# A change to a kernel

A Trainium2 kernel in Tile. Each change is traced through the code before it is run; then its result is given, and at the end why.

## The inputs

From the reference program:

~~~python
D_MODEL = 1024
BATCH = 1
SEQ = 2048
DEPTH = 1
DEC_BATCH = 8
DEC_SEQ = 4
PAST_LEN = 16384
PAGE_SIZE = 128
MIX_WIDTH = D_MODEL
DN_WIDTH = MIX_WIDTH // 2
DN_HEADS = 4
DN_HEAD_DIM = DN_WIDTH // DN_HEADS
GLA_WIDTH = MIX_WIDTH - DN_WIDTH
GLA_HEADS = 4
GLA_HEAD_DIM = GLA_WIDTH // GLA_HEADS
GLA_GATE_RANK = 16
GLA_GATE_NORM = 16.0
CONV_WIDTH = 4
DN_CHUNK = 64
GLA_CHUNK = 16
D_FF = 4 * D_MODEL
EPS = 1e-6
IN_SIZES = (3 * DN_WIDTH, DN_WIDTH, DN_HEADS, DN_HEADS, GLA_WIDTH, GLA_WIDTH, GLA_WIDTH, GLA_WIDTH, GLA_GATE_RANK)
IN_COLS = 3 * DN_WIDTH + DN_WIDTH + 2 * DN_HEADS + 4 * GLA_WIDTH + GLA_GATE_RANK
kernel_name = "hymba_gdn_gla_adaln_step"
_drawn_inputs = setup_inputs
def setup_inputs(seed: int = 0) -> dict:
    key = jax.random.key(seed)
    ks = jax.random.split(key, 24)
    nrm = jax.random.normal
    dt = jnp.exp(jax.random.uniform(ks[10], (DEPTH, DN_HEADS)) * (math.log(0.1) - math.log(0.001)) + math.log(0.001))
    return {
        "x_prompt": nrm(ks[0], (BATCH, SEQ, D_MODEL), jnp.float32),
        "x_sample": nrm(ks[1], (DEC_BATCH, DEC_SEQ, D_MODEL), jnp.float32),
        "state_dn_conv": nrm(ks[2], (DEPTH, DEC_BATCH, CONV_WIDTH - 1, 3 * DN_WIDTH), jnp.float32),
        "state_dn": 0.5 * nrm(ks[3], (DEPTH, DEC_BATCH, DN_HEADS, DN_HEAD_DIM, DN_HEAD_DIM), jnp.float32),
        "state_gla": 0.5 * nrm(ks[4], (DEPTH, DEC_BATCH, GLA_HEADS, GLA_HEAD_DIM, GLA_HEAD_DIM), jnp.float32),
        "c_prompt": nrm(ks[5], (BATCH, D_MODEL), jnp.float32),
        "c_sample": nrm(ks[6], (DEC_BATCH, D_MODEL), jnp.float32),
        "w_ada": 0.5 * D_MODEL ** -0.5 * nrm(ks[7], (DEPTH, D_MODEL, 6 * D_MODEL), jnp.float32),
        "b_ada": 0.01 * nrm(ks[8], (DEPTH, 6 * D_MODEL), jnp.float32),
        "w_norm1": 1.0 + 0.02 * nrm(ks[9], (DEPTH, D_MODEL), jnp.float32),
        "w_in": D_MODEL ** -0.5 * nrm(ks[11], (DEPTH, D_MODEL, IN_COLS), jnp.float32),
        "w_conv": CONV_WIDTH ** -0.5 * nrm(ks[12], (DEPTH, CONV_WIDTH, 3 * DN_WIDTH), jnp.float32),
        "dn_a_log": jnp.log(jax.random.uniform(ks[13], (DEPTH, DN_HEADS), jnp.float32, 1.0, 16.0)),
        "dn_dt_bias": dt + jnp.log(-jnp.expm1(-dt)),
        "w_dn_norm": 1.0 + 0.02 * nrm(ks[14], (DEPTH, DN_HEAD_DIM), jnp.float32),
        "w_gla_g2": GLA_GATE_RANK ** -0.5 * nrm(ks[15], (DEPTH, GLA_GATE_RANK, GLA_WIDTH), jnp.float32),
        "b_gla_g": 0.1 * nrm(ks[16], (DEPTH, GLA_WIDTH), jnp.float32),
        "w_gla_norm": 1.0 + 0.02 * nrm(ks[17], (DEPTH, GLA_HEAD_DIM), jnp.float32),
        "w_o": MIX_WIDTH ** -0.5 * nrm(ks[18], (DEPTH, MIX_WIDTH, D_MODEL), jnp.float32),
        "w_norm2": 1.0 + 0.02 * nrm(ks[19], (DEPTH, D_MODEL), jnp.float32),
        "w_up": D_MODEL ** -0.5 * nrm(ks[20], (DEPTH, D_MODEL, D_FF), jnp.float32),
        "w_down": D_FF ** -0.5 * nrm(ks[21], (DEPTH, D_FF, D_MODEL), jnp.float32),
        "w_norm_f": 1.0 + 0.02 * nrm(ks[22], (D_MODEL,), jnp.float32),
    }
def setup_inputs(seed=0):
    import zlib
    import numpy as np
    out = dict(_drawn_inputs(seed))
    spreads = {}
    factors = {'w_dn_norm': 8.0, 'w_gla_norm': 8.0, 'w_norm2': 6.025, 'w_norm_f': 2.813}
    for name, (base, spread) in spreads.items():
        noise = np.random.default_rng([zlib.crc32(name.encode()), seed]).standard_normal(out[name].shape)
        drawn = base * np.exp(spread * noise) if base else spread * noise
        out[name] = __import__('jax').numpy.asarray(drawn.astype(out[name].dtype))
    for name, factor in factors.items():
        out[name] = (out[name] * factor).astype(out[name].dtype)
    return out
~~~

## The kernel

This version passes the check below. Parts that the changes do not touch are left out, as marked.

~~~python
from contextlib import ExitStack
import numpy as np
import concourse.bass as bass
import concourse.tile as tile
from concourse import mybir
from concourse._compat import with_exitstack
F32 = mybir.dt.float32
F32R = mybir.dt.float32r
BF16 = mybir.dt.bfloat16
I32 = mybir.dt.int32
AF = mybir.ActivationFunctionType
ALU = mybir.AluOpType
ADD, SUB, MUL, MAX, MIN = ALU.add, ALU.subtract, ALU.mult, ALU.max, ALU.min
P = 128
D = 1024
# ... lines 16 to 19 left out
OFF = [32, 0, 0, 0]
TG = [544, 512, 512, 512]
# ... lines 22 to 24 left out
def _consts():
    i = np.arange(P)
    f = {}
    f["ident"] = np.eye(P)
    f["ones"] = np.ones((P, P))
    f["triu"] = (i[:, None] <= i[None, :]) * 1.0
    s = np.zeros((P, 32))
    j = np.arange(32)
    same = (j[:, None] // 4 == j[None, :] // 4)
    tri_s = np.zeros((P, 32)); tri_s[:32] = same & (j[:, None] <= j[None, :])
    same_s = np.zeros((P, 32)); same_s[:32] = same
    seq_s = np.zeros((P, 8)); seq_s[:32] = (j[:, None] // 4 == np.arange(8)[None, :])
# ... lines 37 to 43 stand in the diff
    b["onesb"] = np.ones((P, P))
    b["ma"] = np.where(i[:, None] <= i[None, :], 0.0, -1e30)
    b["mb"] = np.where(i[:, None] > i[None, :], 0.0, 1e30)
    e = np.zeros((P, 16))
    for k in (0, 32, 64):
        e[k:k + 16] = np.eye(16)
    b["sel"] = e
    r = np.ones((P, 544))
# ... lines 52 to 54 left out
    def pack(d, at):
        o = 0
        for k, v in d.items():
            at[k] = (o, v.shape[1])
            o += v.shape[1]
        return np.concatenate(list(d.values()), axis=1).astype(np.float32)
# ... lines 61 to 63 left out
def tile_trunk(ctx: ExitStack, tc: tile.TileContext, a: dict):
    nc = tc.nc
    V, S, G, T, Y = nc.vector, nc.scalar, nc.gpsimd, nc.tensor, nc.sync
    const = ctx.enter_context(tc.tile_pool(name="const", bufs=1))
    wp = ctx.enter_context(tc.tile_pool(name="wp", bufs=2))
# ... lines 69 to 74 left out
    def cps():
        return pp.tile([P, 512], F32, name="cps", bufs=3)
    hp = ctx.enter_context(tc.tile_pool(name="hp", bufs=4))
    stage = ctx.enter_context(ExitStack())
# ... lines 79 to 84 stand in the diff
    G.dma_start(out=cb, in_=a["cb"])
    def c32(k):
        o, n = NC32[k]
        return cf[:, o:o + n]
    def cbf(k):
        o, n = NCB[k]
        return cb[:, o:o + n]
# ... lines 92 to 105 stand in the diff
    dnp = load("dn_par", [P, 8])
    whn = load("w_hn", [P, 2])
    bg = load("b_gla", [P, 4])
    cst = load("st_conv", [P, 12, 8, 3])
    def sigm(x):
        V.tensor_scalar(out=x, in0=x, scalar1=1e18, scalar2=None, op0=MIN)
        S.activation(out=x, in_=x, func=AF.Ln, bias=1.0)
        S.activation(out=x, in_=x, func=AF.Exp, scale=-1.0)
    cs = const.tile([P, 8, 32], F32, name="cs")
    S.activation(out=cs, in_=cT, func=AF.Exp, scale=-1.0)
    sigm(cs)
    V.tensor_tensor(out=cs, in0=cs, in1=cT, op=MUL)
    modT = const.tile([P, 48, 9], F32, name="modT")
    def ada(cb, wt):
        ps = cps()
        for hf in range(2):
            w = wt[hf]
            Y.dma_start(out=w, in_=a["w_ada"][hf * 512:hf * 512 + 512, cb * 512:cb * 512 + 512].rearrange("(k p) c -> p k c", p=P))
# ... lines 124 to 126 left out
        V.tensor_copy(out=ms, in_=ps)
        pt = cps()
        for j in range(4):
            T.matmul(pt[:, 32 * j:32 * j + 32], lhsT=ms[:, j * P:(j + 1) * P], rhs=c32("id32"), start=True, stop=True)
        V.tensor_tensor(out=modT[:, 4 * cb:4 * cb + 4, :], in0=pt[:, 0:128].rearrange("p (j r) -> p j r", j=4)[:, :, 0:9],
                        in1=bada[:, 4 * cb:4 * cb + 4].unsqueeze(2).broadcast_to([P, 4, 9]), op=ADD)
    def mid_tiles():
        return [mp.tile([P, 4, 512], F32, name=t) for t in ("vt", "Um")]
    def mod_scale(t, v0, k, f0, f1):
        V.scalar_tensor_tensor(out=t[:, f0:f1, :], in0=modT[:, v0 + f0:v0 + f1, :], scalar=1.0,
                               in1=wn[:, k, f0:f1].unsqueeze(2).broadcast_to([P, f1 - f0, 9]), op0=ADD, op1=MUL)
    def split(src, n=1024, nk=8):
        raw = wp.tile([P, 1088], F32, name="raw")
        Y.dma_start(out=raw[:, 0:n], in_=src)
        hi = wp.tile([P, 1088], F32R, name="wh")[:, 0:n]
        lo = wp.tile([P, 1088], F32R, name="wl")[:, 0:n]
        S.copy(out=hi, in_=raw[:, 0:n])
        G.tensor_tensor(out=lo, in0=raw[:, 0:n], in1=hi.bitcast(F32), op=SUB)
        return hi.rearrange("p (k c) -> p k c", k=nk), lo.rearrange("p (k c) -> p k c", k=nk)
    def prod(ps, w, x, ks, xs):
        n = len(ks)
        for i, (kw, kx) in enumerate(zip(ks, xs)):
# ... lines 149 to 151 left out
    def proj(g, blk, h):
        w = split(a["w_in"][blk])
        out = []
        for c0, c1 in BLK[g]:
            ps = gps()
# ... lines 157 to 170 stand in the diff
        for c0, c1 in BLK[g]:
# ... lines 172 to 191 stand in the diff
            Y.dma_start(out=xs, in_=a["xT0"][:, :, 0:32])
            e = sp.tile([P, 512], F32, name="t2", bufs=3)[:, 0:256].rearrange("p (k t) -> p k t", k=8)
            S.activation(out=e, in_=xs, func=AF.Square)
            for n in (4, 2):
# ... lines 196 to 203 stand in the diff
        lo = hp.tile([P, 8, 544], F32R, name="hb")
        if g == 0:
            wt = [hp.tile([P, 8, 544], F32, name="hb").rearrange("p k t -> p (k t)") for _ in range(2)]
            wt = [[w[:, i * 2048:i * 2048 + 2048].rearrange("p (k c) -> p k c", k=4) for i in range(2)] for w in wt]
            ada(0, wt[0])
            ada(2, wt[1])
        rb = sq_end(g, acc)
        for q in range(2):
# ... lines 212 to 217 stand in the diff
                xt = sp.tile([P, 512], F32, name="t2", bufs=3)
                xv = xt[:, 0:128].rearrange("p (k t) -> p k t", k=4)
                x4 = xt[:, 0:128].rearrange("p (k b t) -> p k b t", k=4, b=8)
                V.tensor_tensor(out=xv, in0=xs[:, ks, :], in1=rb[:, 0:32].unsqueeze(1).broadcast_to([P, 4, 32]), op=MUL)
                V.tensor_tensor(out=x4, in0=x4, in1=a1[:, ks, 1:9].unsqueeze(3).broadcast_to([P, 4, 8, 4]), op=MUL)
                V.tensor_tensor(out=x4, in0=x4, in1=modT[:, ks, 1:9].unsqueeze(3).broadcast_to([P, 4, 8, 4]), op=ADD)
                V.tensor_copy(out=hi[:, ks, 0:32], in_=xv)
                V.tensor_tensor(out=lo[:, ks, 0:32], in0=xv, in1=hi[:, ks, 0:32].bitcast(F32), op=SUB)
            for k in range(4 * q, 4 * q + 4):
                xt = sp.tile([P, 512], F32, name="t2", bufs=3)
                V.scalar_tensor_tensor(out=xt, in0=xq[q][:, k % 4, :], scalar=a1[:, k, 0:1], in1=rb[:, off:tg], op0=MUL, op1=MUL)
                S.activation(out=hi[:, k, off:tg], in_=xt, func=AF.Identity, bias=modT[:, k, 0:1])
                V.scalar_tensor_tensor(out=lo[:, k, off:tg], in0=xt, scalar=modT[:, k, 0:1],
                                       in1=hi[:, k, off:tg].bitcast(F32), op0=ADD, op1=SUB)
        return hi, lo
    def ts_tiles(g):
        v = mp.tile([P, 4, 256], F32, name="v", bufs=2)
# ... lines 235 to 238 left out
            sms = sp.tile([32, 16], F32, name="gsms")
        return v, sm, vs, sms
    def proj_ts(g, which, h, dst, q):
# ... lines 242 to 248 stand in the diff
            for kk in range(4):
                for i, (hh, w) in enumerate(((0, wh), (0, wl), (1, wh))):
                    T.matmul(ps, lhsT=h[hh][:, 4 * q + kk, c0:c0 + P], rhs=w[:, kk, :],
                             start=(kk == 0 and i == 0), stop=(kk == 3 and i == 2))
            vd, sd = (vs, sms[:, 0:nsm]) if n < 0 else (v[:, n, :], sm[:, n, 0:nsm])
            pv, pd = (ps[0:32, 0:256], ps[0:32, 256:nco]) if n < 0 else (ps[:, 0:256], ps[:, 256:nco])
# ... lines 255 to 257 left out
            else:
                V.tensor_tensor(out=vd, in0=vd, in1=pv, op=ADD)
                V.tensor_tensor(out=sd, in0=sd, in1=pd, op=ADD)
    post, late = [], []
    def flush():
        now = late[:]
        late.clear()
        for f in now:
            f()
    def step(gemm, after=None):
# ... lines 268 to 270 left out
        flush()
# ... lines 272 to 277 left out
    GC = [0, 544, 1056, 1568]
    def gate(g, ct, h, blk):
        for ps, c0, c1 in proj(g, blk, h):
            e = sp.tile([P, 512], F32, name="e", bufs=3)[:, 0:c1 - c0]
            S.activation(out=e, in_=ps, func=AF.Exp, scale=-1.0)
            sigm(e)
            V.tensor_tensor(out=e, in0=ps, in1=e, op=MUL)
            Y.dma_start(out=zscr[ct, :, GC[g] + c0:GC[g] + c1], in_=e)
    def head_out(pso, r, sc, dst, dn, alloc=None):
        nt = sc.shape[-1]
        small = r < P
        on = sp.tile([32, 1, P], F32, name="rrs", bufs=1) if small else sp.tile([P, 4, P], F32, name="on", bufs=1)
        V.tensor_tensor(out=on[0:r, 0:nt], in0=pso, in1=sc.unsqueeze(2).broadcast_to([r, nt, P]), op=MUL)
        def rest():
            pt = (alloc or mps)()
            for n in range(nt):
                T.transpose(out=pt[:, n * r:(n + 1) * r], in_=on[0:r, n, :], identity=ident[0:r, 0:r])
            oc = sp.tile([P, 32], F32, name="ocs", bufs=1) if small else sp.tile([P, 512], F32, name="oc", bufs=1)
            S.activation(out=oc[:, 0:nt * r], in_=pt[:, 0:nt * r], func=AF.Copy, scale=whn[:, dn:dn + 1])
            Y.dma_start(out=dst, in_=oc if len(dst.shape) == 2 else oc.rearrange(N4, s=r))
        late.append(rest)
    def row_sumsq(src, r, nt, acc):
        j = sp.tile([P, P], BF16, name="junk")
        for n in range(nt):
# ... lines 302 to 310 stand in the diff
    wg2 = sp.tile([P, 512], F32, name="oc", bufs=1)[0:16]
    Y.dma_start(out=wg2, in_=a["w_g2"])
    G.memset(g2s.bitcast(F32), 0.0)
    V.tensor_copy(out=g2s[0:16], in_=wg2)
    V.tensor_copy(out=g2s[32:48], in_=wg2)
# ... lines 316 to 321 stand in the diff
        for src, nt, r, c in todo:
            ps = mps()
            for n in range(nt):
                T.transpose(out=ps[0:16, n * r:(n + 1) * r], in_=src[:, n, :] if nt == 4 else src, identity=ident[0:r, 0:r])
# ... lines 326 to 328 left out
            V.tensor_tensor(out=ggT[32:48, c:c + w], in0=ps[0:16, 0:w], in1=ggT[0:16, c:c + w].bitcast(F32), op=SUB)
    B3 = "p (b s) -> p b s"
    N4 = "p (n s) -> p n s"
    def gla_pre(g, hd):
        off, tg = OFF[g], TG[g]
        B = sp.tile([P, 544], F32, name="gB", bufs=1)
        for c0, c1 in BLK[g]:
            ps = mps()[:, 0:c1 - c0]
            T.matmul(ps, lhsT=g2s[:, hd * P:(hd + 1) * P], rhs=ggT[:, c0:c1], start=True, stop=True)
            e = sp.tile([P, 512], F32, name="e", bufs=3)[:, 0:c1 - c0]
            S.activation(out=e, in_=ps, func=AF.Abs, bias=bg[:, hd:hd + 1])
# ... lines 340 to 346 stand in the diff
        Bb = Bp.rearrange(B3, s=32)
        Bm = Bb[:, :, 15]
        Bl = Bp.rearrange(N4, s=P)[:, :, 127]
        arg = sp.tile([P, 512], F32, name="e", bufs=3)
        V.tensor_tensor(out=arg.rearrange(B3, s=32), in0=Bb, in1=Bm.unsqueeze(2).broadcast_to([P, 16, 32]), op=SUB)
        Kd = sp.tile([P, 512], F32, name="gK")
        S.activation(out=Kd, in_=arg, func=AF.Exp, scale=-1.0 / 16)
        Qm = sp.tile([P, 512], F32, name="gQ")
        S.activation(out=Qm, in_=arg, func=AF.Exp, scale=1.0 / 16)
# ... lines 356 to 361 left out
        for I in range(1, 4):
            V.tensor_tensor(out=ex[:, :, o:o + I], in0=Bm4[:, :, I:I + 1].broadcast_to([P, 4, I]), in1=Bm4[:, :, 0:I], op=SUB)
            o += I
        V.tensor_tensor(out=el.rearrange("p (n i) -> p n i", i=4), in0=Bl.unsqueeze(2).broadcast_to([P, 4, 4]), in1=Bm4, op=SUB)
        S.activation(out=ex, in_=ex, func=AF.Exp, scale=1.0 / 16)
        S.activation(out=el, in_=el, func=AF.Exp, scale=1.0 / 16)
        S.activation(out=eq, in_=Bm, func=AF.Exp, scale=1.0 / 16)
        S.activation(out=eb, in_=Bl, func=AF.Exp, scale=1.0 / 16)
# ... lines 370 to 375 left out
        off, Kd, kqs = OFF[g], pre[0], pre[6]
        for ps, c0, c1 in proj(g, (hd // 2) * 6 + hd % 2, h):
# ... lines 378 to 382 left out
        off, Qm, kqs = OFF[g], pre[1], pre[6]
        for ps, c0, c1 in proj(g, (hd // 2) * 6 + 2 + hd % 2, h):
# ... lines 385 to 389 left out
    def gla_mix(g, hd, pre, v, vs):
        off = OFF[g]
        Kd, Qm, ex, el, eq, eb, kqs = pre
        lq = mp.tile([P, 2, 512], F32, name="NL", bufs=2)
        kl, qd = lq[:, 0], lq[:, 1]
        V.tensor_tensor(out=kl.rearrange(B3, s=32), in0=Kd.rearrange(B3, s=32),
                        in1=el.unsqueeze(2).broadcast_to([P, 16, 32]), op=MUL)
        V.tensor_tensor(out=qd.rearrange(B3, s=32), in0=Qm.rearrange(B3, s=32),
                        in1=eq.unsqueeze(2).broadcast_to([P, 16, 32]), op=MUL)
# ... lines 399 to 401 left out
        for I in range(1, 4):
            V.tensor_tensor(out=ko[:, :, o:o + I, :], in0=K4[:, :, 0:I, :],
                            in1=ex[:, :, o:o + I].unsqueeze(3).broadcast_to([P, 4, I, 32]), op=MUL)
            o += I
        K3 = Kd.rearrange(N4, s=P)
        Q3 = Qm.rearrange(N4, s=P)
        ps = mps()
        for n in range(4):
# ... lines 410 to 417 stand in the diff
            for n in range(4):
                T.matmul(pa[i0:i0 + 32, n, i0:i0 + 32], lhsT=K3[:, n, i0:i0 + 32], rhs=Q3[:, n, i0:i0 + 32],
                         start=True, stop=True)
# ... lines 421 to 426 left out
        for I in range(4):
            i0, i1 = 32 * I, 32 * I + 32
            V.copy_predicated(out=at[0:i1, :, i0:i1], mask=tmask[0:i1, i0:i1].unsqueeze(1).broadcast_to([i1, 4, 32]),
                              data=pa[0:i1, :, i0:i1])
        po = mps().rearrange(N4, s=P)
        hh = hd % 2
        for n in range(4):
            vv = v[:, n, hh * P:(hh + 1) * P]
# ... lines 435 to 437 left out
            T.matmul(po[:, n, :], lhsT=at[:, n, :], rhs=vv, start=(St is None), stop=True)
# ... lines 439 to 443 left out
            else:
                V.scalar_tensor_tensor(out=St, in0=St, scalar=eb[:, n:n + 1], in1=pS, op0=MUL, op1=ADD)
# ... lines 446 to 449 left out
        head_out(po, P, ro, oscr[4 + hd, :, GC[g] + off:GC[g] + off + 512], 1)
        if g == 0:
            tasks.append(lambda: gla_sample(hd, kqs, kqs[:, 2], vs[:, hh * P:(hh + 1) * P]))
        if g == NG - 1:
            Y.dma_start(out=a["o_gla_p"][hd], in_=Sg[hd])
    def sample_tile(hd):
        t = mp.tile([P, 16, P], F32, name=("vt", "Um")[hd % 2])
        return t[:, 0:8], t[0:32, 8:16]
# ... lines 458 to 464 stand in the diff
                T.matmul(ps[:, b, :], lhsT=km[:, q * 4 + b, :], rhs=u, start=True, stop=True)
            V.tensor_tensor(out=S0[:, q * 4:q * 4 + 4, :], in0=S0[:, q * 4:q * 4 + 4, :], in1=ps, op=ADD)
        Y.dma_start(out=out_ap, in_=S0)
    def gla_sample(hd, kqs, Bs, vv):
# ... lines 469 to 471 left out
        S.activation(out=qs, in_=Bs, func=AF.Exp, scale=1.0 / 16)
        S.activation(out=ks, in_=Bs, func=AF.Exp, scale=-1.0 / 16)
        V.scalar_tensor_tensor(out=qs, in0=qs, scalar=SCALE, in1=kqs[:, 1], op0=MUL, op1=MUL)
        V.tensor_tensor(out=ks, in0=ks, in1=kqs[:, 0], op=MUL)
# ... lines 476 to 478 left out
        V.tensor_tensor(out=kl.rearrange(b4, s=4), in0=B4[:, :, 3:4].broadcast_to([P, 8, 4]), in1=B4, op=SUB)
        S.activation(out=kl, in_=kl, func=AF.Exp, scale=1.0 / 16)
        V.tensor_tensor(out=kl, in0=kl, in1=kqs[:, 0], op=MUL)
        S.activation(out=db, in_=B4[:, :, 3], func=AF.Exp, scale=1.0 / 16)
        S0, km = sample_tile(hd)
        Y.dma_start(out=S0, in_=a["st_gla"][:, hd])
        ps = cps()
        for b in range(8):
            T.matmul(ps[:, b * 4:b * 4 + 4], lhsT=S0[:, b, :], rhs=qs[:, b * 4:b * 4 + 4], start=True, stop=True)
        oi = sp.tile([P, 32], F32, name="ois", bufs=1)
        V.tensor_copy(out=oi, in_=ps[:, 0:32])
# ... lines 490 to 492 left out
        at = sp.tile([32, 32], F32, name="ats", bufs=1)
        V.tensor_tensor(out=at, in0=ps[0:32, 0:32], in1=c32("tri_s")[0:32], op=MUL)
        kd = sp.tile([32, P], F32, name="kds", bufs=1)
        V.tensor_copy(out=kd, in_=ps[0:32, P:2 * P])
# ... lines 497 to 506 left out
    S.activation(out=negA, in_=dnp[:, 0:4], func=AF.Exp)
    V.tensor_scalar(out=negA, in0=negA, scalar1=-1.0, scalar2=None, op0=MUL)
# ... lines 509 to 516 left out
        V.tensor_tensor(out=x, in0=av, in1=dnp[0:r, 4:8].unsqueeze(2).broadcast_to([r, 4, nt]), op=ADD)
        S.activation(out=e, in_=x, func=AF.Abs)
        S.activation(out=e, in_=e, func=AF.Exp, scale=-1.0)
        S.activation(out=e, in_=e, func=AF.Ln, bias=1.0)
        V.scalar_tensor_tensor(out=e, in0=x, scalar=0.0, in1=e, op0=MAX, op1=ADD)
        V.tensor_tensor(out=gd, in0=e, in1=negA[0:r].unsqueeze(2).broadcast_to([r, 4, nt]), op=MUL)
        S.activation(out=be, in_=bv, func=AF.Exp, scale=-1.0)
        V.tensor_scalar(out=be, in0=be, scalar1=1.0, scalar2=None, op0=ADD)
        V.reciprocal(out=be, in_=be)
    def dn_decay(g, d, sm, sms):
# ... lines 527 to 540 left out
        S.activation(out=eG, in_=ps[:, 0:16], func=AF.Exp)
        S.activation(out=eL, in_=pl[:, 0:16], func=AF.Exp)
        V.tensor_copy(out=Gc, in_=ps[:, 0:16])
        V.tensor_tensor(out=kc, in0=pl[:, 0:16], in1=Gc, op=SUB)
        S.activation(out=kc, in_=kc, func=AF.Exp)
        r1 = sp.tile([16, P], F32, name="gr1", bufs=1)
        V.tensor_copy(out=G3[0:16], in_=pr_[0:16, 0:P])
        V.tensor_tensor(out=r1, in0=pr_[0:16, 0:P], in1=G3[0:16], op=SUB)
        V.tensor_copy(out=G3[32:48], in_=r1)
        V.tensor_tensor(out=G3[64:80], in0=r1, in1=G3[32:48], op=SUB)
        V.tensor_scalar(out=G3n, in0=G3, scalar1=-1.0, scalar2=None, op0=MUL)
# ... lines 552 to 554 left out
        if g == 0:
            gs = sp.tile([32, 4], F32, name="gs", bufs=1)
# ... lines 557 to 576 left out
            for hd in range(4):
                rb = sp.tile([P, P], F32, name="rb")
                V.tensor_scalar(out=rb[0:32], in0=ones[0:32], scalar1=gs[:, hd:hd + 1], scalar2=None, op0=MUL)
                T.matmul(pb[:, hd * 32:hd * 32 + 32], lhsT=rb[0:32], rhs=c32("tri_s")[0:32], start=True, stop=True)
            eGb = sp.tile([P, 4, 32], F32, name="eGbs", bufs=1)
            S.activation(out=eGb, in_=pb[:, 0:128].rearrange("p (h t) -> p h t", h=4), func=AF.Exp)
            Da = sp.tile([32, 4, 32], F32, name="Das", bufs=1)
            Db = sp.tile([32, 4, 32], F32, name="Dbs", bufs=1)
            for hd in range(4):
                for dst, mk in ((Da, "mas"), (Db, "mbs")):
                    V.scalar_tensor_tensor(out=dst[:, hd], in0=pb[0:32, hd * 32:hd * 32 + 32], scalar=Gs[:, hd:hd + 1],
                                           in1=c32(mk)[0:32], op0=SUB, op1=ADD)
            S.activation(out=Da, in_=Da, func=AF.Exp)
            S.activation(out=Db, in_=Db, func=AF.Exp, scale=-1.0)
            d.update(bs=bs, eGs=eGs, kcs=kcs, eLs=eLs, eGb=eGb, Da=Da, Db=Db)
            d["qv"] = sp.tile([P, 4, 3, 32], F32, name="qvs", bufs=1)
    halo = [None, None]
    cso = const.tile([P, 12, 8, 3], F32, name="cso")
    def conv(g, ct, blocks, dst):
        off, tg = OFF[g], TG[g]
        raw = sp.tile([P, 515], F32, name="craw", bufs=1)
        xs = None
        for ps, c0, c1 in blocks:
            if c0 < off:
                xs = sp.tile([P, 8, 7], F32, name="xs")
                S.copy(out=xs[:, :, 3:7], in_=ps[:, 0:32].rearrange("p (b t) -> p b t", t=4))
                S.copy(out=raw[:, 3:3 + c1 - off], in_=ps[:, off:c1])
# ... lines 604 to 613 stand in the diff
            V.scalar_tensor_tensor(out=cp, in0=raw[:, i:i + 512], scalar=wconv[:, ct, i:i + 1], in1=cp, op0=MUL, op1=ADD)
        if g == 0:
            V.tensor_copy(out=xs[:, :, 0:3], in_=cst[:, ct])
            V.tensor_copy(out=cso[:, ct], in_=xs[:, :, 4:7])
            c4 = dst[:, 0:32].rearrange("p (b t) -> p b t", t=4)
            V.tensor_scalar(out=c4, in0=xs[:, :, 0:4], scalar1=wconv[:, ct, 0:1], scalar2=None, op0=MUL)
            for i in range(1, 4):
                V.scalar_tensor_tensor(out=c4, in0=xs[:, :, i:i + 4], scalar=wconv[:, ct, i:i + 1], in1=c4, op0=MUL, op1=ADD)
        e = sp.tile([P, 544], F32, name="ce", bufs=1)
        S.activation(out=e[:, 0:tg], in_=dst[:, 0:tg], func=AF.Exp, scale=-1.0)
        sigm(e[:, 0:tg])
        V.tensor_tensor(out=dst[:, 0:tg], in0=dst[:, 0:tg], in1=e[:, 0:tg], op=MUL)
    def bc4(x, hd, n=P):
        return x[:, hd * 4:hd * 4 + 4].unsqueeze(2).broadcast_to([P, 4, n])
    def decay_mat(hd, gm, mk):
        ps = mps()
        T.matmul(ps, lhsT=onesb[0:96], rhs=gm[0:96], start=True, stop=False)
        T.matmul(ps, lhsT=G3n[0:96], rhs=sel[0:96, hd].unsqueeze(2).broadcast_to([96, 4, P]), start=False, stop=False)
        T.matmul(ps, lhsT=identb, rhs=cbf(mk).unsqueeze(1).broadcast_to([P, 4, P]), start=False, stop=True)
        e = sp.tile([P, 512], F32, name="e", bufs=3)
        S.activation(out=e, in_=ps, func=AF.Exp, scale=1.0 if mk == "ma" else -1.0)
# ... lines 635 to 637 left out
        G.tensor_tensor(out=gm[0:96], in0=sel[0:96, hd].unsqueeze(2).broadcast_to([96, 4, P]),
                        in1=G3[0:96].unsqueeze(1).broadcast_to([96, 4, P]), op=MUL)
# ... lines 640 to 642 left out
    def dn_k(g, hd, d):
        off, tg = OFF[g], TG[g]
# ... lines 645 to 655 left out
        V.tensor_tensor(out=d["kd"][:, hd], in0=pv, in1=bc4(d["kc"], hd), op=MUL)
        rsq(d["rk"][:, s4], d["sk"][:, s4], 1.0, EPS, P)
        V.tensor_tensor(out=d["c1"][:, s4], in0=d["be"][:, s4], in1=d["rk"][:, s4], op=MUL)
        V.scalar_tensor_tensor(out=d["nc"][:, s4], in0=d["c1"][:, s4], scalar=-1.0, in1=d["rk"][:, s4], op0=MUL, op1=MUL)
        V.tensor_tensor(out=d["c2"][:, s4], in0=d["nc"][:, s4], in1=d["eG"][:, s4], op=MUL)
        V.tensor_tensor(out=ex, in0=ex, in1=bc4(d["nc"], hd), op=MUL)
# ... lines 662 to 665 left out
        V.tensor_tensor(out=d["NL"][hd // 2][:, (hd % 2) * 4:(hd % 2) * 4 + 4, :], in0=pk, in1=ex, op=MUL)
    def dn_inverse(d):
        scr = dp.tile([16, 4, 32, 32], F32, name="scr")
        for pr in range(2):
            for b in range(4):
                Y.dma_start(out=scr[8 * pr:8 * pr + 8, b].rearrange("m i j -> i m j"),
                            in_=d["NL"][pr][32 * b:32 * b + 32, :, 32 * b:32 * b + 32])
        Lb = mp.tile([P, 4, 4, P], F32, name="vt")[0:64, 0:2].rearrange("p a b (c j) -> p (a b c) j", j=32)
        Y.dma_start(out=Lb, in_=scr.rearrange("m b i j -> (m b) i j"))
        Tb = mp.tile([P, 4, 4, P], F32, name="Um")[0:64, 0:2].rearrange("p a b (c j) -> p (a b c) j", j=32)
        tb = sp.tile([64, 256], F32, name="tb", bufs=1)
        V.tensor_copy(out=Tb, in_=Lb)
        V.memset(Tb.rearrange("p i j -> p (i j)")[:, 0:1024:33], 1.0)
        for j in range(1, 31):
            t = tb[:, 0:(31 - j) * j].rearrange("p (i c) -> p i c", c=j)
            V.tensor_tensor(out=t, in0=Lb[:, j + 1:32, j:j + 1].broadcast_to([64, 31 - j, j]),
                            in1=Tb[:, j:j + 1, 0:j].broadcast_to([64, 31 - j, j]), op=MUL)
            V.tensor_tensor(out=Tb[:, j + 1:32, 0:j], in0=Tb[:, j + 1:32, 0:j], in1=t, op=ADD)
        scr2 = dp.tile([16, 4, 32, 32], F32, name="scr2")
        Y.dma_start(out=scr2.rearrange("m b i j -> (m b) i j"), in_=Tb)
        Um_ = mp.tile([P, 4, 4, P], F32, name="Um")
# ... lines 687 to 693 stand in the diff
            Um = Um_[:, hd]
            NL = d["NL"][hd // 2][:, (hd % 2) * 4:(hd % 2) * 4 + 4, :]
            V.transpose(out=Um.rearrange("p m s -> p (m s)"), in_=Tm.rearrange("p m s -> p (m s)"))
            lo, up = [slice(q + 32, q + 64) for q in (0, 64)], [slice(q, q + 32) for q in (0, 64)]
            ps = cps().rearrange(N4, s=P)
            for n in range(4):
                for x, y in zip(up, lo):
                    T.matmul(ps[x, n, y], lhsT=NL[y, n, x], rhs=Um[y, n, y], start=True, stop=True)
# ... lines 702 to 705 left out
            for n in range(4):
                for x, y in zip(up, lo):
                    T.matmul(p1[x, n, y], lhsT=Tm[x, n, x], rhs=yt[x, n, y], start=True, stop=True)
                    T.matmul(p1[y, n, x], lhsT=yt[x, n, y], rhs=Tm[x, n, x], start=True, stop=True)
            for x, y in zip(up, lo):
                V.tensor_copy(out=Um[x, :, y], in_=p1[x, :, y])
                V.tensor_copy(out=Tm[y, :, x], in_=p1[y, :, x])
            ps = cps().rearrange(N4, s=P)
            for n in range(4):
                T.matmul(ps[0:64, n, 0:64], lhsT=NL[64:128, n, 0:64], rhs=Um[64:128, n, 64:128], start=True, stop=True)
# ... lines 716 to 724 left out
    def dn_q(g, hd, d):
        off, tg = OFF[g], TG[g]
# ... lines 727 to 733 left out
        S.activation(out=qd, in_=ps, func=AF.Exp)
        V.tensor_tensor(out=qd, in0=qd, in1=qT[:, off:tg], op=MUL)
# ... lines 736 to 739 left out
        V.tensor_tensor(out=d["at"][:, hd], in0=pq, in1=ex, op=MUL)
# ... lines 741 to 750 left out
    def dn_v(g, hd, d):
        off, tg = OFF[g], TG[g]
# ... lines 753 to 756 left out
        V.tensor_tensor(out=d["vt"][:, hd], in0=ps.rearrange(N4, s=P), in1=bc4(d["c1"], hd), op=MUL)
# ... lines 758 to 760 left out
        off = OFF[g]
# ... lines 762 to 773 left out
                    V.scalar_tensor_tensor(out=r, in0=ps, scalar=c2[:, i:i + 1], in1=d["vt"][:, hd, n, :], op0=MUL, op1=ADD)
# ... lines 775 to 803 left out
    def dn_sample(hd, kT, qT, vT, d):
        def t32(nm, w=P):
            return sp.tile([32, w], F32, name=nm, bufs=1)
        S0, km = sample_tile(hd)
        Y.dma_start(out=S0, in_=a["st_dn"][:, hd])
# ... lines 809 to 818 left out
        V.tensor_tensor(out=cc[:, 0:1], in0=d["bs"][:, hd:hd + 1], in1=rk[:, 0:1], op=MUL)
        V.scalar_tensor_tensor(out=cc[:, 1:2], in0=cc[:, 0:1], scalar=-1.0, in1=rk[:, 0:1], op0=MUL, op1=MUL)
        V.tensor_tensor(out=cc[:, 2:3], in0=cc[:, 1:2], in1=d["eGs"][:, hd:hd + 1], op=MUL)
        kd = t32("kds")
        V.tensor_scalar(out=kd, in0=kqv[0:32, 0, :], scalar1=d["kcs"][:, hd:hd + 1], scalar2=None, op0=MUL)
        v1 = t32("v1s")
        V.tensor_scalar(out=v1, in0=kqv[0:32, 2, :], scalar1=cc[:, 0:1], scalar2=None, op0=MUL)
        kq = sp.tile([P, 8, 2, 4], F32, name="kqs", bufs=1)
        V.tensor_copy(out=kq[:, :, 0, :], in_=kT.rearrange("p (b t) -> p b t", t=4))
        V.tensor_tensor(out=kq[:, :, 1, :], in0=qT.rearrange("p (b t) -> p b t", t=4),
                        in1=d["eGb"][:, hd].rearrange("p (b t) -> p b t", t=4), op=MUL)
# ... lines 830 to 833 left out
        V.tensor_copy(out=kqS.rearrange("p w (b t) -> p b w t", t=4), in_=ps[:, 0:64].rearrange("p (b w t) -> p b w t", b=8, w=2))
# ... lines 835 to 839 left out
        V.scalar_tensor_tensor(out=r, in0=ps[0:32, 0:P], scalar=cc[:, 2:3], in1=v1, op0=MUL, op1=ADD)
        N = t32("Ns", 32)
        V.scalar_tensor_tensor(out=N, in0=ps[0:32, P:P + 32], scalar=cc[:, 1:2], in1=d["Db"][:, hd], op0=MUL, op1=MUL)
        at = t32("ats", 32)
        V.tensor_tensor(out=at, in0=ps[0:32, P + 32:P + 64], in1=d["Da"][:, hd], op=MUL)
        NT = t32("NTs", 32)
        V.transpose(out=NT, in_=N)
# ... lines 847 to 850 left out
        V.tensor_copy(out=N2, in_=ps[0:32, 0:32])
        V.tensor_tensor(out=r, in0=r, in1=ps[0:32, P:2 * P], op=ADD)
# ... lines 853 to 855 left out
        V.tensor_tensor(out=u, in0=r, in1=ps[0:32, 0:P], op=ADD)
# ... lines 857 to 862 left out
        V.tensor_scalar(out=so[0:32, 0:1], in0=so[0:32, 0:1], scalar1=rk[:, 1:2], scalar2=rk[:, 1:2], op0=MUL, op1=MUL)
        rsq(ro[0:32, 0:1], so[0:32, 0:1], 1.0 / P, EPS, 32)
        V.tensor_tensor(out=ro[0:32, 0:1], in0=ro[0:32, 0:1], in1=rk[:, 1:2], op=MUL)
        head_out(po.unsqueeze(1), 32, ro[0:32, 0:1], oscr[hd, :, 0:32], 0, cps)
        state_update(hd, S0, km, kd, u, d["eLs"][:, hd], a["o_dn_s"][hd])
    def prep_o(g, to, tz):
        tg = TG[g]
# ... lines 870 to 886 left out
    def group(g):
# ... lines 888 to 926 left out
        halo[:] = [halo[-1], sp.tile([P, 12, 3], F32, name="halo")]
# ... lines 928 to 939 left out
        d["vt"] = mp.tile([P, 4, 4, P], F32, name="vt")
# ... lines 941 to 963 left out
    Y.dma_start(out=a["o_conv_p"], in_=halo[1])
    stage.close()
    mp = ctx.enter_context(tc.tile_pool(name="mp2", bufs=1))
    sp = ctx.enter_context(tc.tile_pool(name="sp2", bufs=2))
# ... lines 968 to 972 left out
    def gated_add(out, ps, gv, x, c0, c1, off):
        lo = max(c0, off)
        V.scalar_tensor_tensor(out=out[:, lo:c1], in0=ps[:, lo - c0:c1 - c0], scalar=modT[:, gv, 0:1],
                               in1=x[:, lo:c1], op0=MUL, op1=ADD)
        if c0 < off:
            t = sp.tile([P, 32], F32, name="gas")
            V.tensor_tensor(out=t.rearrange("p (b t) -> p b t", t=4), in0=ps[:, 0:32].rearrange("p (b t) -> p b t", t=4),
                            in1=modT[:, gv, 1:9].unsqueeze(2).broadcast_to([P, 8, 4]), op=MUL)
            V.tensor_tensor(out=out[:, 0:32], in0=x[:, 0:32], in1=t, op=ADD)
    def out_proj(g, oh, ol, xk):
        tg = TG[g]
        acc = sp.tile([P, 544], F32, name="cv")
        for k in range(8):
            w = split(a["w_o"][k])
            xr = sp.tile([P, 544], F32, name="xr")
            Y.dma_start(out=xr[:, 0:tg], in_=a["xT0"][:, k, :] if g == 0 else a["xT"][g - 1, :, k, :])
            for c0, c1 in BLK[g]:
# ... lines 990 to 995 stand in the diff
        off, tg = OFF[g], TG[g]
        rb = sq_end(g, acc)
        hi = hp.tile([P, 8, 544], F32R, name="hb")
        lo = hp.tile([P, 8, 544], F32R, name="hb")
        for k in range(8):
            t = sp.tile([P, 544], F32, name="xr")
            V.scalar_tensor_tensor(out=t[:, off:tg], in0=xk(k)[:, off:tg], scalar=a2[:, k, 0:1], in1=rb[:, off:tg],
                                   op0=MUL, op1=MUL)
            if off:
                b4 = "p (b t) -> p b t"
                V.tensor_tensor(out=t[:, 0:32], in0=xk(k)[:, 0:32], in1=rb[:, 0:32], op=MUL)
                V.tensor_tensor(out=t[:, 0:32].rearrange(b4, t=4), in0=t[:, 0:32].rearrange(b4, t=4),
                                in1=a2[:, k, 1:9].unsqueeze(2).broadcast_to([P, 8, 4]), op=MUL)
                V.tensor_tensor(out=t[:, 0:32].rearrange(b4, t=4), in0=t[:, 0:32].rearrange(b4, t=4),
                                in1=modT[:, 24 + k, 1:9].unsqueeze(2).broadcast_to([P, 8, 4]), op=ADD)
                V.tensor_copy(out=hi[:, k, 0:32], in_=t[:, 0:32])
                V.tensor_tensor(out=lo[:, k, 0:32], in0=t[:, 0:32], in1=hi[:, k, 0:32].bitcast(F32), op=SUB)
            S.activation(out=hi[:, k, off:tg], in_=t[:, off:tg], func=AF.Identity, bias=modT[:, 24 + k, 0:1])
            V.scalar_tensor_tensor(out=lo[:, k, off:tg], in0=t[:, off:tg], scalar=modT[:, 24 + k, 0:1],
                                   in1=hi[:, k, off:tg].bitcast(F32), op0=ADD, op1=SUB)
        return hi, lo
    def up(w, g, hh, ah, f):
        for c0, c1 in BLK[g]:
            ps = bps()[:, 0:c1 - c0]
            prod(ps, w, (lambda q: hh[0][:, q, c0:c1], lambda q: hh[1][:, q, c0:c1]), range(8), range(8))
# ... lines 1021 to 1025 left out
            V.tensor_tensor(out=ah[2 + f // 2][:, f % 2, c0:c1], in0=r, in1=hi.bitcast(F32), op=SUB)
    def down(w, g, ah, dd, k, xk):
        for c0, c1 in BLK[g]:
            ps = bps()[:, 0:c1 - c0]
# ... lines 1030 to 1035 stand in the diff
        x1 = [[mp.tile([P, 2, 544], F32, name=t) for t in (UX, UA)[half][4 * i:4 * i + 4]] for i in range(2)]
        xs = [lambda k, i=i: x1[i][k // 2][:, k % 2, 0:TG[gs[i]]] for i in range(2)]
        if half == 0:
            o_next[1] = prep_o(1, "xo", "zo")
# ... lines 1040 to 1046 stand in the diff
                for f in range(4):
# ... lines 1048 to 1053 stand in the diff
                    for dd in range(2):
                        for i, g in enumerate(gs):
                            down(w, g, ah[i], dd, dq * 2 + dd, xs[i])
        if half == 0:
            o_next = [prep_o(2, "xo", "zo"), prep_o(3, "xo", "zo")]
        for i, g in enumerate(gs):
            tg = TG[g]
            acc = sp.tile([P, 544], F32, name="cv")
            for dq in range(4):
                w = split(a["w_down"][7, dq])
# ... lines 1064 to 1075 stand in the diff
def _layout(x):
    f = {}
    xp, xs = x["x_prompt"][0], x["x_sample"].reshape(32, D)
    f["xT0"] = np.concatenate([xs, xp[:512]], 0).T.reshape(8, P, 544).transpose(1, 0, 2)
    f["xT"] = np.stack([xp[512 * g:512 * g + 512].T.reshape(8, P, 512).transpose(1, 0, 2) for g in (1, 2, 3)])
    c = np.concatenate([x["c_prompt"], x["c_sample"], np.zeros((23, D), x["c_prompt"].dtype)], 0)
    f["cT"] = c.T.reshape(8, P, 32).transpose(1, 0, 2)
    f["w_ada"] = x["w_ada"][0]
    f["b_ada"] = x["b_ada"][0].reshape(48, P).T
    f["w_norms"] = np.stack([x["w_norm1"][0], x["w_norm2"][0], x["w_norm_f"]]).reshape(3, 8, P).transpose(2, 0, 1)
# ... lines 1086 to 1095 left out
    f["w_in"] = _blocks(np.concatenate([wi[:, c0:c0 + P] for c0 in cols], 1))
    t0 = np.concatenate([wi[:, gv:gv + 256], wi[:, ab:ab + 8]], 1)
    t1 = np.concatenate([wi[:, gv + 256:gv + 512], wi[:, gg:gg + 16]], 1)
# ... lines 1099 to 1116 left out
def _outputs(r):
# ... lines 1118 to 1123 left out
    ds, gs = r["o_dn_s"].transpose(2, 0, 1, 3)[None], r["o_gla_s"].transpose(2, 0, 1, 3)[None]
    return tuple(np.ascontiguousarray(t) for t in (yp, ys, cp, dp, gp, cs, ds, gs))
# ... lines 1126 to 1139 left out
~~~

## The check

Each version is built for the chip and then run in the instruction-level simulator with its race detector on. The run must end, and the outputs must be finite and agree with the reference within bounds. A version can fail by a data race, a semaphore race, a deadlock, NaN or inf, wrong values, a read of memory that it has not written, or a refusal by the build. The simulator fills memory that was never written with NaN and refuses most reads of bytes that still belong to an earlier tile. Tile gives a tile its slot at its first write; tiles of one tag take their slots in the order in which the code first writes them, while other ready work may be reordered; a deadlock over slots is found when the kernel is built.

## Change 1, to the kernel above

~~~diff
--- before.py
+++ after.py
@@ -37,7 +37,6 @@
     mas = np.zeros((P, 32)); mas[:32] = np.where(same & (j[:, None] <= j[None, :]), 0.0, -1e30)
     mbs = np.zeros((P, 32)); mbs[:32] = np.where(same & (j[:, None] > j[None, :]), 0.0, 1e30)
     f["tri_s"], f["same_s"], f["seq_s"], f["mas"], f["mbs"] = tri_s, same_s, seq_s, mas, mbs
-    f["mhalf"] = np.full((P, 16), -0.5)
     f["id32"] = np.tile(np.eye(32), (4, 1))
     b = {}
     b["identb"] = np.eye(P)
@@ -79,6 +78,11 @@
     mp = stage.enter_context(tc.tile_pool(name="mp", bufs=1))
     sp = stage.enter_context(tc.tile_pool(name="sp", bufs=2))
     S.preload_act_table_set("natural_log_exp_and_others")
+    cT = sp.tile([P, 512], F32, name="on", bufs=1)[:, 0:256].rearrange("p (k c) -> p k c", k=8)
+    Y.dma_start(out=cT, in_=a["cT"])
+    xq0 = [mp.tile([P, 4, 512], F32, name=t) for t in ("vt", "Um")]
+    for q in range(2):
+        Y.dma_start(out=xq0[q], in_=a["xT0"][:, 4 * q:4 * q + 4, 32:544])
     cf = const.tile([P, CF.shape[1]], F32, name="cf")
     Y.dma_start(out=cf, in_=a["cf"])
     cb = const.tile([P, CB.shape[1]], BF16, name="cb")
@@ -92,14 +96,11 @@
     ident, ones, triu = c32("ident"), c32("ones"), c32("triu")
     identb, onesb = cbf("identb"), cbf("onesb")
     sel = cbf("sel").rearrange("p (h n) -> p h n", h=4)
-    mhalf = c32("mhalf")
     tmask = triu.bitcast(I32)
     def load(name, shape):
         t = const.tile(shape, F32, name=name)
         Y.dma_start(out=t, in_=a[name])
         return t
-    cT = sp.tile([P, 512], F32, name="on", bufs=1)[:, 0:256].rearrange("p (k c) -> p k c", k=8)
-    Y.dma_start(out=cT, in_=a["cT"])
     bada = load("b_ada", [P, 48])
     wn = load("w_norms", [P, 3, 8])
     wconv = load("w_conv", [P, 12, 4])
@@ -157,14 +158,20 @@
             prod(ps[:, 0:c1 - c0], w, (lambda k: h[0][:, k, c0:c1], lambda k: h[1][:, k, c0:c1]), range(8), range(8))
             out.append((ps[:, 0:c1 - c0], c0, c1))
         return out
-    def sq_add(acc, k, x, eng=V):
+    def sq_add(acc, k, x):
         n = acc.shape[-1]
         if k == 0:
             S.activation(out=acc, in_=x, func=AF.Square)
         else:
             e = sp.tile([P, 544], F32, name="ce", bufs=1)[:, 0:n]
             S.activation(out=e, in_=x, func=AF.Square)
-            eng.tensor_tensor(out=acc, in0=acc, in1=e, op=ADD)
+            V.tensor_tensor(out=acc, in0=acc, in1=e, op=ADD)
+    def rsqrt(r, v):
+        S.activation(out=r, in_=v, func=AF.Ln)
+        S.activation(out=r, in_=r, func=AF.Exp, scale=-0.5)
+        V.scalar_tensor_tensor(out=v, in0=v, scalar=-0.5, in1=r, op0=MUL, op1=MUL)
+        V.tensor_tensor(out=v, in0=v, in1=r, op=MUL)
+        V.scalar_tensor_tensor(out=r, in0=v, scalar=1.5, in1=r, op0=ADD, op1=MUL)
     def sq_end(g, acc):
         tg = TG[g]
         rb = sp.tile([P, 544], F32, name="cv")
@@ -172,20 +179,18 @@
             ps = mps()[:, 0:c1 - c0]
             T.matmul(ps, lhsT=ones, rhs=acc[:, c0:c1], start=True, stop=True)
             V.tensor_scalar(out=acc[:, c0:c1], in0=ps, scalar1=1.0 / D, scalar2=EPS, op0=MUL, op1=ADD)
-        v, r = acc[:, 0:tg], rb[:, 0:tg]
-        S.activation(out=r, in_=v, func=AF.Ln)
-        S.activation(out=r, in_=r, func=AF.Exp, scale=-0.5)
-        V.scalar_tensor_tensor(out=v, in0=v, scalar=-0.5, in1=r, op0=MUL, op1=MUL)
-        V.tensor_tensor(out=v, in0=v, in1=r, op=MUL)
-        V.scalar_tensor_tensor(out=r, in0=v, scalar=1.5, in1=r, op0=ADD, op1=MUL)
+        rsqrt(rb[:, 0:tg], acc[:, 0:tg])
         return rb
     a1 = const.tile([P, 8, 9], F32, name="a1")
     a2 = const.tile([P, 8, 9], F32, name="a2")
     def prep_x(g):
         off, tg = OFF[g], TG[g]
-        xq = mid_tiles()
-        for q in range(2):
-            Y.dma_start(out=xq[q], in_=a["xT0"][:, 4 * q:4 * q + 4, 32:544] if g == 0 else a["xT"][g - 1, :, 4 * q:4 * q + 4, :])
+        if g == 0:
+            xq = xq0
+        else:
+            xq = mid_tiles()
+            for q in range(2):
+                Y.dma_start(out=xq[q], in_=a["xT"][g - 1, :, 4 * q:4 * q + 4, :])
         acc = sp.tile([P, 544], F32, name="cv")
         if g == 0:
             xs = sp.tile([P, 512], F32, name="t2", bufs=3)[:, 0:256].rearrange("p (k t) -> p k t", k=8)
@@ -196,8 +201,9 @@
                 V.tensor_tensor(out=e[:, 0:n, :], in0=e[:, 0:n, :], in1=e[:, n:2 * n, :], op=ADD)
             V.tensor_tensor(out=acc[:, 0:32], in0=e[:, 0, :], in1=e[:, 1, :], op=ADD)
         for k in range(8):
-            sq_add(acc[:, off:tg], k, xq[k // 4][:, k % 4, :], V if g == 0 else G)
+            sq_add(acc[:, off:tg], k, xq[k // 4][:, k % 4, :])
         return xq, xs if g == 0 else None, acc
+    ts_w = []
     def prep_h(g, xq, xs, acc):
         off, tg = OFF[g], TG[g]
         hi = hp.tile([P, 8, 544], F32R, name="hb")
@@ -212,6 +218,8 @@
             ks = slice(4 * q, 4 * q + 4)
             if g == 0:
                 if q:
+                    for i in range(2):
+                        ts_w.append(split(a["w_ts%d" % i][0], 1056 + 32 * i, 4))
                     ada(1, wt[0])
                     ada(3, wt[1])
                 mod_scale(a1, 8, 0, 4 * q, 4 * q + 4)
@@ -242,7 +250,7 @@
         nsm = 8 if which == 0 else 16
         nco = 256 + nsm
         v, sm, vs, sms = dst
-        wh, wl = split(a["w_ts%d" % which][q], 4 * nco, 4)
+        wh, wl = ts_w.pop(0) if ts_w else split(a["w_ts%d" % which][q], 4 * nco, 4)
         for n in ([-1] if g == 0 else []) + list(range(4)):
             ps = gps()[:, 0:nco]
             c0 = 0 if n < 0 else OFF[g] + n * P
@@ -302,9 +310,9 @@
             S.activation(out=j[0:r], in_=src[:, n, :], func=AF.Square, accum_out=acc[:, n:n + 1])
     def rsq(dst, src, mul, add, r):
         n = src.shape[-1]
-        t = sp.tile([P, 8], F32, name="rsqt")
-        V.tensor_scalar(out=t[0:r, 0:n], in0=src, scalar1=mul, scalar2=add, op0=MUL, op1=ADD)
-        G.tensor_tensor(out=dst, in0=t[0:r, 0:n], in1=mhalf[0:r, 0:n], op=ALU.pow)
+        t = sp.tile([P, 8], F32, name="rsqt")[0:r, 0:n]
+        V.tensor_scalar(out=t, in0=src, scalar1=mul, scalar2=add, op0=MUL, op1=ADD)
+        rsqrt(dst, t)
     Sg = [None] * 4
     Sd = [None] * 4
     g2s = const.tile([P, 512], F32R, name="g2s")
@@ -316,6 +324,8 @@
     V.tensor_tensor(out=g2s[64:80], in0=wg2, in1=g2s[0:16].bitcast(F32), op=SUB)
     ggT = const.tile([P, 544], F32R, name="ggT")
     G.memset(ggT.bitcast(F32), 0.0)
+    gat = sp.tile([P, 4, P], F32, name="gat", bufs=1)
+    G.memset(gat, 0.0)
     def gate_rank(g, sm, sms):
         off = OFF[g]
         todo = [(sm, 4, P, off)] + ([(sms, 1, 32, 0)] if g == 0 else [])
@@ -340,7 +350,7 @@
             S.activation(out=e, in_=e, func=AF.Exp, scale=-1.0)
             S.activation(out=e, in_=e, func=AF.Ln, bias=1.0)
             V.tensor_scalar(out=B[:, c0:c1], in0=ps, scalar1=bg[:, hd:hd + 1], scalar2=0.0, op0=ADD, op1=MIN)
-            G.tensor_tensor(out=B[:, c0:c1], in0=B[:, c0:c1], in1=e, op=SUB)
+            V.tensor_tensor(out=B[:, c0:c1], in0=B[:, c0:c1], in1=e, op=SUB)
         V.tensor_tensor_scan(out=B[:, 0:tg], data0=cbf("reset")[:, 32 - off:32 - off + tg], data1=B[:, 0:tg],
                              initial=0.0, op0=MUL, op1=ADD)
         Bp = B[:, off:tg]
@@ -410,8 +420,7 @@
             T.transpose(out=ps[:, n * P:(n + 1) * P], in_=kl[:, n * P:(n + 1) * P], identity=ident)
         kd = sp.tile([P, 4, P], F32, name="gkd", bufs=1)
         S.copy(out=kd, in_=ps.rearrange(N4, s=P))
-        at = sp.tile([P, 4, P], F32, name="gat", bufs=1)
-        G.memset(at, 0.0)
+        at = gat
         pa = mps().rearrange(N4, s=P)
         for I in range(4):
             i0 = 32 * I
@@ -458,7 +467,7 @@
     def state_update(hd, S0, km, kd, u, dec, out_ap):
         V.tensor_tensor(out=km, in0=kd.unsqueeze(1).broadcast_to([32, 8, P]),
                         in1=c32("seq_s")[0:32].unsqueeze(2).broadcast_to([32, 8, P]), op=MUL)
-        G.tensor_tensor(out=S0, in0=S0, in1=dec.unsqueeze(2).broadcast_to([P, 8, P]), op=MUL)
+        V.tensor_tensor(out=S0, in0=S0, in1=dec.unsqueeze(2).broadcast_to([P, 8, P]), op=MUL)
         for q in range(2):
             ps = cps().rearrange(N4, s=P)
             for b in range(4):
@@ -604,10 +613,10 @@
             else:
                 S.copy(out=raw[:, 3 + c0 - off:3 + c1 - off], in_=ps)
         if g == 0:
-            G.memset(raw[:, 0:3], 0.0)
+            V.memset(raw[:, 0:3], 0.0)
         else:
-            G.tensor_copy(out=raw[:, 0:3], in_=halo[0][:, ct, :])
-        G.tensor_copy(out=halo[1][:, ct, :], in_=raw[:, 512:515])
+            V.tensor_copy(out=raw[:, 0:3], in_=halo[0][:, ct, :])
+        V.tensor_copy(out=halo[1][:, ct, :], in_=raw[:, 512:515])
         cp = dst[:, off:tg]
         V.tensor_scalar(out=cp, in0=raw[:, 0:512], scalar1=wconv[:, ct, 0:1], scalar2=None, op0=MUL)
         for i in range(1, 4):
@@ -687,7 +696,7 @@
         d["Um"] = Um_
         for hd in range(4):
             Tm = sp.tile([P, 4, P], F32, name="t2", bufs=3)
-            G.memset(Tm, 0.0)
+            V.memset(Tm, 0.0)
             for b in range(4):
                 Y.dma_start(out=Tm[32 * b:32 * b + 32, :, 32 * b:32 * b + 32],
                             in_=scr2[4 * hd:4 * hd + 4, b].rearrange("m i j -> i m j"))
@@ -990,6 +999,8 @@
                 ps = bps()[:, 0:c1 - c0]
                 prod(ps, w, (lambda q: oh[:, q, c0:c1], lambda q: ol[:, q, c0:c1]), range(8), range(8))
                 gated_add(xk(k), ps, 16 + k, xr, c0, c1, OFF[g])
+            if k == 0:
+                flush()
             sq_add(acc[:, 0:tg], k, xk(k))
         return acc
     def norm2(g, acc, xk):
@@ -1030,6 +1041,13 @@
             prod(ps, w, (lambda f: ah[f // 2][:, f % 2, c0:c1], lambda f: ah[2 + f // 2][:, f % 2, c0:c1]),
                  range(dd * 4, dd * 4 + 4), range(4))
             gated_add(xk(k), ps, 40 + k, xk(k), c0, c1, OFF[g])
+    def last_norm(g, acc, xk):
+        tg = TG[g]
+        rb = sq_end(g, acc)
+        for k in range(8):
+            t = xk(k)
+            V.scalar_tensor_tensor(out=t, in0=t, scalar=wn[:, 2, k:k + 1], in1=rb[:, 0:tg], op0=MUL, op1=MUL)
+            Y.dma_start(out=a["o_y"][k, :, GC[g]:GC[g] + tg], in_=t)
     o_next = [h, None]
     for half in range(2):
         gs = (0, 1) if half == 0 else (2, 3)
@@ -1040,7 +1058,8 @@
         hh = []
         for i, g in enumerate(gs):
             acc = out_proj(g, *o_next[i], xs[i])
-            hh.append(norm2(g, acc, xs[i]))
+            hh.append(None)
+            late.append(lambda i=i, g=g, acc=acc: hh.__setitem__(i, norm2(g, acc, xs[i])))
         for ch in range(8):
             ah = [[mp.tile([P, 2, 544], F32R, name=t) for t in (UA, UX)[half][4 * i:4 * i + 4]] for i in range(2)]
             for its in (((0,), (1,)) if ch == 0 else ((0, 1),)):
@@ -1048,6 +1067,7 @@
                     w = split(a["w_up"][ch * 4 + f])
                     for i in its:
                         up(w, gs[i], hh[i], ah[i], f)
+                    flush()
             if ch < 7:
                 for dq in range(4):
                     w = split(a["w_down"][ch, dq])
@@ -1064,12 +1084,11 @@
                 for dd in range(2):
                     k = dq * 2 + dd
                     down(w, g, ah[i], dd, k, xs[i])
+                    if k == 0:
+                        flush()
                     sq_add(acc[:, 0:tg], k, xs[i](k))
-            rb = sq_end(g, acc)
-            for k in range(8):
-                t = xs[i](k)
-                V.scalar_tensor_tensor(out=t, in0=t, scalar=wn[:, 2, k:k + 1], in1=rb[:, 0:tg], op0=MUL, op1=MUL)
-                Y.dma_start(out=a["o_y"][k, :, GC[g]:GC[g] + tg], in_=t)
+            late.append(lambda g=g, acc=acc, x=xs[i]: last_norm(g, acc, x))
+    flush()
 def _blocks(w):
     k, n = w.shape
     return np.ascontiguousarray(w.reshape(k // P, P, n // P, P).transpose(2, 1, 0, 3)).reshape(n // P, P, (k // P) * P)
~~~

### Trace

1. The diff, in order.
- `_consts`: the `mhalf` columns go.
- `cT` (tag `on`) and two tiles `xq0` (tags `vt`, `Um`) are loaded earlier.
- `sq_add` loses `eng`, and `rsqrt` is split out of `sq_end`.
- `prep_x` uses `xq0` for group 0.
- `ts_w` preloads two splits (tags `raw`, `wh`, `wl`, two slots each), and `proj_ts` pops them.
- `rsq` calls `rsqrt` in place of a GpSimd pow.
- `gat` is allocated and cleared once, and `gla_mix` reuses it.
- Several GpSimd ops become VectorE ops: the gate subtraction, `S0` decay, halo copies and memsets.
- `out_proj`, the up loop and the last down loop gain `flush()`.
- `norm2` and the new `last_norm` become closures in `late`, with a final `flush()` after the half loop.

2. `mhalf`: offsets come from `pack`, which recomputes `at[k] = (o, v.shape[1])`, so later constants shift together. The printed user, `rsq`, no longer names it. No stale offset shows.

3. `cT` and `xq0`: are `sp`, `mp` and `a` defined by then? Both pools are entered in the lines directly above. `prep_x(0)` takes `xq0`, filled from `xT0[:, 4q:4q+4, 32:544]`, the slice it read before. `cT` is read by the Exp into `cs` and by the multiply, both after its DMA. Closed by a full write before each read.

4. `rsqrt(dst, t)`: does Newton get the right operands? `r = exp(-0.5 ln v)`, `v = -0.5 v r`, `v = v r`, `r = (v + 1.5) r`. At v = 4: r = 0.5, v becomes -1, then -0.5, and r = 1.0 × 0.5 = 0.5. `t` is a fresh `rsqt` tile, so `src` survives, and `EPS` keeps v positive in the printed calls. The printed operands start at partition 0, so the two-quadrant hazard that the Trainium skill's VectorE page describes does not arise in them. Ln and Exp stay within the preloaded `natural_log_exp_and_others` set.

5. `ts_w`: widths are 1056 = 4·264 and 1088 = 4·272, matching `4 * nco` for `which` 0 and 1, and `raw` holds 1088. Two splits fill both slots of each tag; `ada(1)` and `ada(3)` use `wt` and no split. The pop is right if the first two `proj_ts` calls are (0, q=0) then (1, q=0). Those calls are in lines left out, so nothing is concluded from them.

6. `gat`: does an earlier head leave values below the diagonal? `copy_predicated` writes rows `0:i1`, columns `i0:i1`, under `tmask`, which is row ≤ column. For I=0 that is rows 0–31, columns 0–31; for I=3 rows 0–127, columns 96–127. Every upper entry is rewritten each head, and no lower entry is written by these lines. Reuse against the PE reads of `at` is ordered by Tile's dependency tracking on the one tile. The zeros stand.

7. Engine moves: the gate `tensor_tensor`, `S0` times `dec`, the `raw[:, 0:3]` memset or copy, the `halo` copy and the `Tm` memset all have SBUF operands in F32, legal on VectorE. The bytes written are unchanged and Tile derives the waits afresh.

8. `norm2` deferral, half 0. Trip i=0: `out_proj(0)` flushes nothing at k=0; `hh = [None]`; the closure is queued with `acc` bound. Trip i=1: `out_proj(1)` flushes at k=0, so `hh[0]` is set; `hh` grows to two and the second closure is queued. At ch=0, its=(0,), f=0, `up` reads `hh[0]`, then `flush()` sets `hh[1]`. The pass its=(1,) follows. No `None` reaches `up`. The closure names `xs` and `hh` freely, but it runs before half 1 rebinds them.

9. `last_norm` deferral, half 0. For i=0 the closure for group 0 is queued after its eight down products. For i=1, `down` at k=0 is followed by `flush()`, so group 0 is finished while `x1` is still half 0's. Then the closure for group 1 is queued with `g=1`, its own `acc` and `x=xs[1]`. No flush follows inside half 0; the final `flush()` is indented outside the half loop. So group 1's closure crosses into half 1.

10. What does the bound `x` reach there? Its body is `lambda k, i=i: x1[i][k // 2][:, k % 2, 0:TG[gs[i]]]`. Only `i` is a default; `x1` and `gs` are variables of `tile_trunk`, looked up at the call. Binding `x=xs[i]` freezes the function object, not the tiles it looks up.

11. Half 1 sets `gs = (2, 3)` and rebinds `x1` to new tiles under the `UA` names. `out_proj(2)` at k=0 writes `x1[0][0]` through `gated_add`, then `flush()` runs `last_norm(1, acc_old, x_old)`. `x_old(0)` is now half 1's `x1[1][0][:, 0, 0:512]`, meant for group 3. Who has written it? Group 3's `out_proj` is the next trip, so nobody has.

12. Would a shape mismatch stop it sooner? `TG[1]` and `TG[3]` are both 512, so `t` and `rb[:, 0:512]` agree. The instruction is `scalar_tensor_tensor(out=t, in0=t, ...)`, which reads the tile as input in the very instruction that would first write it. Its `UA` slot previously held half 0's `ah` tiles, so the bytes are an earlier tile's or unwritten. The same occurs for all eight k. Group 1's real columns of `o_y`, 1056−512=544 through 1055, would get this data too, so the output would also be wrong were the read allowed.

13. The remaining closures: group 2's runs in group 3's down loop and group 3's in the final `flush()`, both with half 1's `x1` still bound. Those are sound.

14. Weighing: the unseen `proj_ts` order is only an open point. The late lookup of `x1` follows from printed lines on every schedule, because it is decided while Python traces the code. The forecast is a refused read of a tile not yet written, met when group 1's deferred final norm runs inside half 1's first output projection; wrong values in `o_y` would come only behind that.

Verdict before the run: it reads memory that it has not written, or goes out of bounds (chance of passing: 4 in 100).

### Result

The version read memory that it had not written, or went out of bounds.

~~~text
RuntimeError: Attempt to read data for sbuf tensor a4_21277 (id: 2350) accessed memory that's potentially conflicting with
  - a4_20287 (line 1064, id: 2233)
~~~

## Trying a fix

Steps 10 to 12 found it. Line 1064 makes the `ah` tiles, so a4_20287 is half 0's; a4_21277 is likely half 1's unwritten `x1[1][0]`. The accessor must keep its own half's `x1` and `gs`; binding them there repairs every deferred caller.

~~~diff
--- before.py
+++ after.py
@@ -1053,5 +1053,5 @@
         gs = (0, 1) if half == 0 else (2, 3)
         x1 = [[mp.tile([P, 2, 544], F32, name=t) for t in (UX, UA)[half][4 * i:4 * i + 4]] for i in range(2)]
-        xs = [lambda k, i=i: x1[i][k // 2][:, k % 2, 0:TG[gs[i]]] for i in range(2)]
+        xs = [lambda k, i=i, x1=x1, gs=gs: x1[i][k // 2][:, k % 2, 0:TG[gs[i]]] for i in range(2)]
         if half == 0:
             o_next[1] = prep_o(1, "xo", "zo")
~~~

Group 1's deferred norm now reaches half 0's written tiles, before half 1's `ah` takes their tags. With two `cv` slots, the first writes run old `acc`, `rb`, new `acc`; the old `acc` ends in `sq_end`, so no cycle shows. The `norm2` closures run inside their own half and are sound. No tile is added. The unseen order of the `proj_ts` calls remains the main risk, and a pass is likely. Chance of passing: 87 in 100.

The patched version passed the check.

The run bears out that `xs` needed its own half's `x1`. The try says `gs` too, but here the bound `gs` makes no difference: the only norm that crosses halves is group 1's, and `TG[1]` and `TG[3]` are both 512. It passed, though it was not run on a chip, and the hunks were not tested alone. The patch cures the fault, adds no order and gives up nothing of the change: the norms stay deferred. Matching `a4` to `x1[1][0]` guesses at the left-out `UA`, as "likely" admits. The `norm2` closures also look up `hh` and `xs` late, but are flushed in their own half.

## Why change 1 failed

The deciding rule is Python's late lookup of closure variables, and it comes from the code. The refusal of an earlier tile's bytes comes from the check. Before the change each group's final norm ran inline in its own trip, while `x1` and `gs` were still its half's. By the code a chip would be harmed (not run): group 1's part of `o_y` would be stored from the wrong tiles.

The trace in hindsight. The forecast was right. Steps 9 to 12 decided it, and they hold. The message settles step 12's alternative: the bytes belonged to an earlier tile. Step 8's "flushes nothing at k=0" rests on left-out lines, since `head_out` also appends to `late`. Step 5 left the `proj_ts` order open; the patched version keeps `ts_w` and passes, as it keeps what steps 6 to 8 trace. Step 12's wrong `o_y` is the same fault, absent from the patched version.

To carry over. When work is deferred across a loop trip, check every variable that the queued function, and any function bound into it, looks up only when called. Binding a lambda as a default does not fix the tiles which that lambda finds later.
